# A change to a kernel

A Trainium2 kernel in Tile. Each change is traced through the code before it is run; then its result is given, and at the end why.

## The inputs

From the reference program:

~~~python
D_MODEL = 1024
BATCH = 1
SEQ = 256
DEPTH = 2
CHUNK = 64
N_EVEN = (DEPTH + 1) // 2
N_ODD = DEPTH // 2
EPS = 1e-6
ROPE_THETA = 10000.0
GM_GROUPS = 4
GM_GROUP_DIM = 128
GM_WIDTH = GM_GROUPS * GM_GROUP_DIM
GM_BLOCK = 128
MLA_HEADS = 8
MLA_Q_RANK = 384
MLA_KV_RANK = 256
MLA_NOPE = 64
MLA_ROPE = 32
MLA_V = 64
MLA_QK = MLA_NOPE + MLA_ROPE
ATTN_BLOCK = 128
EVEN_IN = 2 * GM_WIDTH + MLA_Q_RANK + MLA_KV_RANK + MLA_ROPE
EVEN_MIX = GM_WIDTH + MLA_HEADS * MLA_V
RET_HEADS = 4
RET_QK = 256
RET_V = 512
ODD_IN = 2 * RET_HEADS * RET_QK + 2 * RET_HEADS * RET_V
ODD_MIX = RET_HEADS * RET_V
D_FF = -(-8 * D_MODEL // (3 * 256)) * 256
D_FF_2 = 4096
LN_EPS = 1e-5
NORM_EPS = 1e-6
H_A = 4
DK_A = 128
DV_A = 128
CONV_K = 4
A_QK = H_A * DK_A
A_V = H_A * DV_A
H_B = 4
D_B = 128
B_PREV = 8
REL_CLIP = 128
B_W = H_B * D_B
H_C = 8
HKV_C = 2
G_C = H_C // HKV_C
D_C = 64
WINDOW = 128
C_PREV = WINDOW // CHUNK
C_Q = H_C * D_C
C_KV = HKV_C * D_C
N_BRANCH = 3
D_IN = sum(IN_SPLITS)
def setup_inputs(seed=0):
    out = dict(first_inputs(seed))
    for name, value in second_inputs(seed + 1).items():
        if name != "x":
            out[name + "_2"] = value
    return out
def setup_inputs(seed=0):
    import zlib
    import numpy as np
    out = dict(_drawn_inputs(seed))
    spreads = {}
    factors = {'mla_q_a_norm': 4.038,
     'mla_kv_a_norm': 2.821,
     'mla_k_norm': 3.88,
     'b_in_2': 8.0,
     'a_log_2': 4.578,
     'gdn_norm_g_2': 43.766,
     'rel_bias_2': 29.594,
     'sinks_2': 186.88,
     'b_gate_2': 8.0,
     'dt_bias_2': 2.832,
     'w_br_c_2': 2.714}
    for name, (base, spread) in spreads.items():
        noise = np.random.default_rng([zlib.crc32(name.encode()), seed]).standard_normal(out[name].shape)
        drawn = base * np.exp(spread * noise) if base else spread * noise
        out[name] = jnp.asarray(drawn.astype(out[name].dtype))
    for name, factor in factors.items():
        out[name] = (out[name] * factor).astype(out[name].dtype)
    return out
~~~

## The kernel

This version passes the check below. Parts that the changes do not touch are left out, as marked.

~~~python
import numpy as np
import concourse.bass as bass
from concourse import mybir
F32 = mybir.dt.float32
F32R = mybir.dt.float32r
AF = mybir.ActivationFunctionType
ALU = mybir.AluOpType
AX = mybir.AxisListType
D = 1024
ALPHA = float(np.float32(4.0 ** 0.25))
BIG = 1.0e30
LEVELS = (4, 8, 16, 32)
AHEAD = 4
HEAD = 2
TAIL = 3
ACC = 4
LINE = 512
FIRST = 16512
class Nothing:
    def __getattr__(self, n):
        return self
    def __call__(self, *a, **k):
        return self
    def __getitem__(self, i):
        return self
    def __enter__(self):
        return self
    def __exit__(self, *a):
        return False
def f32(a):
    return np.asarray(a, dtype=np.float32)
def const_masks():
    i = np.arange(128)
    parts = [np.eye(128), i[:, None] <= i[None, :], i[:, None] > i[None, :], i[:, None] // 4 == i[None, :] // 4]
    for s in LEVELS:
        same = (i[:, None] // (2 * s)) == (i[None, :] // (2 * s))
        parts.append(same & (i[:, None] % (2 * s) < s) & (i[None, :] % (2 * s) >= s))
    return f32(np.concatenate([f32(p) for p in parts], axis=1))
def const_rope(half):
    inv = f32(np.float64(10000.0) ** -(np.arange(half) / half))
    ang = f32(np.arange(256, dtype=np.float32)[:, None] * inv[None, :])
    return f32(np.cos(np.float64(ang))), f32(np.sin(np.float64(ang)))
def const_decay():
    lg = np.log(1.0 - 2.0 ** (-5.0 - np.arange(4)))
    m = np.arange(128)[:, None]
    out = np.zeros((128, 4, 384))
    for h in range(4):
        for j0, m0, o in ((0, 0, 0), (128, 128, 256)):
            n = 256 if o == 0 else 128
            d = (j0 + np.arange(n))[None, :] - (m0 + m)
            out[:, h, o:o + n] = np.where(d >= 0, np.exp(lg[h] * np.maximum(d, 0)), 0.0) / 16.0
    return f32(out.reshape(128, -1))
def const_alibi():
    def tab(q, k, prev):
        ok = (k[None, :] // 64 <= q[:, None] // 64) & (k[None, :] // 64 >= q[:, None] // 64 - prev)
        return np.where(ok, np.abs(q[:, None] - k[None, :]), BIG)
    a = np.arange(256)
    return f32(np.concatenate([tab(a[:128], a[:128], 2), tab(a[128:], a, 2)], axis=1))
def const_mla_rows():
    t = np.arange(256)
    q = np.stack([t // 64 == 0, t // 64 == 2]).astype(np.float32)
    k = np.stack([t // 64 == 1, t // 64 == 3]).astype(np.float32) * np.float32(-BIG)
    return f32(np.stack([np.tile(q[:, None], (1, 8, 1)), np.tile(k[:, None], (1, 8, 1))]).reshape(4, 2048))
def relpos_table(rel):
    q = np.arange(128)
    full = []
    for q0, nk in ((0, 128), (128, 256)):
        d = (q0 + q)[:, None] - np.arange(nk)[None, :]
        ok = np.arange(nk)[None, :] // 64 <= (q0 + q)[:, None] // 64
        t = rel[:, np.clip(d, -63, 128) + 63]
        t = np.where(ok[None], t, np.float32(-BIG))
        full.append(t.transpose(1, 0, 2).reshape(128, -1))
    return np.concatenate(full, axis=1)
def kslab(w, k0, k1, c0, c1):
    return w[128 * k0:128 * k1, c0:c1].reshape(k1 - k0, 128, c1 - c0).transpose(1, 0, 2)
def kslab2(w, k0, k1, *cols):
    return np.concatenate([kslab(w, k0, k1, c0, c1) for c0, c1 in cols], axis=2)
class Layout:
    def __init__(self):
        self.n = 0
        self.parts = []
    def add(self, n, fn):
        o = self.n
        self.n += n
        self.parts.append(fn)
        return o
class Net:
    def __init__(self, tc, dram, rec):
# ... lines 89 to 99 left out
        self.ready = {}
        self.hold = False
        self.pend = {}
    def prep(self):
# ... lines 104 to 108 left out
        hi = self.wp.tile([128, n], F32R, tag="hi", bufs=4, name="hi")
        lo = self.wp.tile([128, n], F32R, tag="lo", bufs=4, name="lo")
        h = (n // 2 + 63) // 64 * 64
        for a, b in ((0, h), (h, n)):
            raw = self.wp.tile([128, 1024], F32, tag="raw", bufs=5, name="raw")[:, 0:b - a]
            self.nc.sync.dma_start(raw, src[:, a:b])
            self.nc.scalar.copy(hi[:, a:b], raw)
            self.nc.vector.tensor_tensor(out=lo[:, a:b], in0=raw, in1=hi[:, a:b].bitcast(F32), op=ALU.subtract)
        self.ready[i] = (hi, lo)
        if i == 3:
            self.late_consts()
    def pump(self):
        while not self.recording and not self.hold and self.made < min(self.used + AHEAD, len(self.units)):
            self.prep()
    def more(self):
        if not self.recording and self.made < min(self.used + AHEAD, len(self.units)):
            self.prep()
    def unit(self, shape, fn):
        if self.recording:
            n = int(np.prod(shape))
            off = self.units[-1][2] + 128 * int(np.prod(self.units[-1][0])) if self.units else 0
            self.units.append((tuple(shape), fn, off))
            return Nothing(), Nothing()
        i = self.used
        assert self.units[i][0] == tuple(shape)
        while self.made <= i:
            self.prep()
        self.used += 1
        hi, lo = self.ready.pop(i)
        if len(shape) == 2:
            return tuple(t.rearrange("p (k n) -> p k n", k=shape[0]) for t in (hi, lo))
        return hi, lo
    def row(self, key, n, fn, tag=None):
        if self.recording:
            if key not in self.rows:
                self.rows[key] = self.rowlay.add(n, fn)
            return Nothing()
        o = self.rows[key]
        t = self.tile(n)
        self.nc.sync.dma_start(t, self.dram["rows"][o:o + n].partition_broadcast(128))
        return t
    def col(self, key, n, fn):
        if self.recording:
            if key not in self.cols:
                self.cols[key] = self.collay.add(n, fn)
            return Nothing()
        o = self.cols[key]
        return self.colt[:, o:o + n]
    def table(self, name, n, o=0):
        if self.recording:
            return Nothing()
        t = self.tile(n)
        self.nc.sync.dma_start(t, self.dram[name][:, o:o + n])
        return t
    def tile(self, *free, dt=F32):
        n = int(np.prod(free))
        for tag, size, bufs in (("c", 16, 24), ("c2", 64, 10), ("s1", 272, 4), ("s2", 512, 22), ("s2x", 544, 2), ("s4", 1024, 11)):
            if n <= size:
                break
        else:
            raise ValueError(n)
        t = self.sp.tile([128, size], dt, tag=tag, bufs=bufs, name=tag)
        t = t[:, 0:n]
        if len(free) == 2:
            t = t.rearrange("p (a b) -> p a b", a=free[0])
        elif len(free) == 3:
            t = t.rearrange("p (a b c) -> p a b c", a=free[0], b=free[1])
        return t
    def acc(self):
        return self.pp.tile([128, 512], F32, tag="acc", bufs=ACC, name="acc")
    def work(self):
        return self.pp.tile([128, 512], F32, tag="work", bufs=8 - ACC, name="work")
    def mm(self, out, l, r, start=True, stop=True):
        self.nc.tensor.matmul(out, lhsT=l, rhs=r, start=start, stop=stop)
    def mm3(self, out, l, r, start, stop):
        self.mm(out, l[0], r[0], start, False)
        self.mm(out, l[0], r[1], False, False)
        self.mm(out, l[1], r[0], False, stop)
    def tr(self, out, src):
        self.nc.tensor.transpose(out, src, self.ident)
    def tt(self, out, a, b, op):
        self.nc.vector.tensor_tensor(out=out, in0=a, in1=b, op=op)
    def mul(self, out, a, b):
        self.tt(out, a, b, ALU.mult)
    def add(self, out, a, b):
        self.tt(out, a, b, ALU.add)
    def sub(self, out, a, b):
        self.tt(out, a, b, ALU.subtract)
    def stt(self, out, a, s, b, op0, op1):
        self.nc.vector.scalar_tensor_tensor(out=out, in0=a, scalar=s, in1=b, op0=op0, op1=op1)
    def ts(self, out, a, s1, s2, op0, op1):
        self.nc.vector.tensor_scalar(out=out, in0=a, scalar1=s1, scalar2=s2, op0=op0, op1=op1)
    def act(self, out, a, fn, scale=1.0, bias=0.0, accum=None):
        k = {} if accum is None else {"accum_out": accum}
        self.nc.scalar.activation(out=out, in_=a, func=fn, scale=scale, bias=bias, **k)
    def cp(self, out, a):
        self.nc.scalar.copy(out, a)
    def vcp(self, out, a):
        self.nc.vector.tensor_copy(out, a)
    def split(self, hi, lo, src):
        self.cp(hi, src)
        self.sub(lo, src, hi.bitcast(F32))
    def rsqrt(self, out, a, scale, eps, n):
        self.nc.gpsimd.tensor_scalar(out=out, in0=a, scalar1=scale, scalar2=eps, op0=ALU.mult, op1=ALU.add)
        self.nc.gpsimd.tensor_tensor(out=out, in0=out, in1=self.nh[:, 0:n], op=ALU.pow)
    def bc(self, a, m):
        return a.unsqueeze(2).to_broadcast([128, a.shape[1], m]) if not self.recording else a
    def bh(self, a, h):
        return a.unsqueeze(1).to_broadcast([128, h, a.shape[1]]) if not self.recording else a
    def block(self, b, n, units, xT, cb):
        ps = self.acc() if self.gacc else self.work()
        nk = sum(u[2] for u in units)
        i = 0
        for hi, lo, kk in units:
            for k in range(kk):
                l = tuple(t[:, i, 128 * b:128 * b + 128] for t in xT)
                self.mm3(ps[:, 0:n], l, (hi[:, k], lo[:, k]), i == 0, i == nk - 1)
                i += 1
                if i % 4 == 0 and i < nk:
                    yield
        cb(b, ps)
        yield
    def group(self, n, units, xT, cb):
        self.need_x(1)
        for b in range(2):
            yield from self.block(b, n, units, xT, cb)
        self.pump()
    def opening(self, groups):
        groups = [(n, self.col_units(key, cols), cb) for n, key, cols, cb in groups]
        self.need_x(0)
        for b in range(2):
            for n, units, cb in groups:
                for i, _ in enumerate(self.block(b, n, units, self.xT, cb)):
                    if b == 0 and i == 0 and units is groups[-1][1]:
                        self.need_x(1)
                    yield
    def col_units(self, key, cols, K=8, per=4):
        units = []
        n = sum(c1 - c0 for c0, c1 in cols)
        for k in range(0, K, per):
            def fn(inp, k=k):
                return kslab2(key(inp), k, k + per, *cols)
            units.append(self.unit((per, n), fn) + (per,))
        return units
    def bgroup(self, key, cols, cb, K=8, per=4):
        n = sum(c1 - c0 for c0, c1 in cols)
        yield from self.group(n, self.col_units(key, cols, K, per), self.xT, cb)
    def apair(self, key, cols, cb):
        def fn(inp):
            return kslab2(key(inp), 0, 8, *cols)
        u = self.unit((8, 256), fn)
        self.need_x(1)
        yield from self.pair_tiles(u, 0, self.xT, 8, cb)
        self.pump()
    def pair_tiles(self, u, c0, xT, K, cb):
        ps = self.acc() if self.gacc else self.work()
        for j in range(2):
            c = slice(c0 + 128 * j, c0 + 128 * j + 128)
            for k in range(K):
                self.mm3(ps[:, 256 * j:256 * j + 256], (u[0][:, k, c], u[1][:, k, c]), (xT[0][:, k], xT[1][:, k]), k == 0, k == K - 1)
            if j == 0 and K == 8:
                yield
        cb(ps)
        yield
    def outproj(self, key, r0, xT, y, first, last, K=4, per=2):
        units = []
        for k in range(0, K, per):
            def fn(inp, k=k):
                return kslab(key(inp), r0 + k, r0 + k + per, 0, 1024)
            units.append(self.unit((per, 1024), fn))
        for b in range(2):
            for k in range(K):
                hi, lo = units[k // per]
                for n in range(2):
                    self.mm3(y[b][n], tuple(t[:, k, 128 * b:128 * b + 128] for t in xT),
                             (hi[:, k % per, 512 * n:512 * n + 512], lo[:, k % per, 512 * n:512 * n + 512]),
                             first and k == 0, last and k == K - 1)
                if k % 2 == 1 and k < K - 1:
# ... lines 287 to 290 left out
    def outlast(self, key, r0, xTs, y, first):
        n = 2 * len(xTs)
        def unit(i):
            return self.unit((2, 1024), lambda inp: kslab(key(inp), r0 + 2 * i, r0 + 2 * i + 2, 0, 1024))
        def emit(i, b, w):
            xT = xTs[i // 2]
            xT = xT() if callable(xT) else xT
            for k in range(2):
                for h in range(2):
                    self.mm3(y[b][h], tuple(t[:, 2 * (i % 2) + k, 128 * b:128 * b + 128] for t in xT),
                             (w[0][:, k, 512 * h:512 * h + 512], w[1][:, k, 512 * h:512 * h + 512]),
                             first and i == 0 and k == 0, i == n - 1 and k == 1)
        for i in range(n - TAIL):
            w = unit(i)
            for b in range(2):
                emit(i, b, w)
# ... lines 307 to 310 left out
        for b in range(2):
            for i in range(n - TAIL, n):
                if b == 0:
                    ws[i] = unit(i)
                    if i == n - TAIL:
                        self.pump()
                        self.hold = True
                emit(i, b, ws[i])
                yield ("block", b) if i == n - 1 else ("near" if b and i == n - 2 else "part", b)
    def to_T(self, src, b, dst, n, k0=0):
        for q in range(0, n, 4):
            m = min(4, n - q)
            ps = self.work()
            for k in range(m):
                self.tr(ps[:, 128 * k:128 * k + 128], src[:, 128 * (q + k):128 * (q + k) + 128])
            p = ps[:, 0:128 * m].rearrange("p (k t) -> p k t", k=m)
            s = slice(k0 + q, k0 + q + m), slice(128 * b, 128 * b + 128)
            self.split(dst[0][:, s[0], s[1]], dst[1][:, s[0], s[1]], p)
    def pair(self, n):
        return self.tile(n, 256, dt=F32R), self.tile(n, 256, dt=F32R)
    def need_x(self, b):
        for i in range(b + 1):
            if i in self.pend:
                self.pend.pop(i)()
                if i == 1:
                    self.hold = False
                    self.pump()
    def new_xT(self):
        self.xT = tuple(self.xp.tile([128, 8, 256], F32R, tag=t, bufs=1, name=t) for t in ("xh", "xl"))
    def load_next(self, how):
        self.how = how
        if how[0] == "rms":
            self.gain = self.row(("norm", how[1], how[2]), D, lambda inp: inp[how[1]][how[2]])
        elif how[0] in ("ln", "out"):
            _, name, l, _ = how
            self.gain = self.row((name, "g", l), D, lambda inp: inp[f"{name}_g_2"][l])
            self.bias = self.row((name, "b", l), D, lambda inp: inp[f"{name}_b_2"][l])
    def rms_rstd(self, x, halves):
        junk = self.tile(1024)
        if halves:
            ss, r = self.tile(2), self.tile(1)
            for n in range(2):
                s = slice(512 * n, 512 * n + 512)
                self.act(junk[:, s], x[:, s], AF.Square, scale=1.0 / 32, accum=ss[:, n:n + 1])
            self.nc.gpsimd.tensor_scalar(out=r, in0=ss[:, 1:2], scalar1=ss[:, 0:1], scalar2=1e-6, op0=ALU.add, op1=ALU.add)
            self.nc.gpsimd.tensor_tensor(out=r, in0=r, in1=self.nh[:, 0:1], op=ALU.pow)
            return r
        ss = self.tile(1)
        self.act(junk, x, AF.Square, accum=ss)
        r = self.tile(1)
        self.rsqrt(r, ss, 1.0 / D, 1e-6, 1)
        return r
    def finish(self, b, y):
        how = self.how
        x = self.x[b]
        if how[0] in ("rms", "plain"):
            z = x if y is None else self.tile(1024)
            for n in range(2 if y is not None else 0):
                s = slice(512 * n, 512 * n + 512)
                self.add(z[:, s], x[:, s], y[n])
            if how[0] == "plain":
                self.x[b] = ax = self.tile(1024)
                def post():
                    self.to_T(z, b, self.xT, 8)
                    self.act(ax, z, AF.Copy, scale=ALPHA)
                self.pend[b] = post
                return
            r = self.rms_rstd(z, y is None)
            h = self.tile(1024)
            for n in range(2):
                s = slice(512 * n, 512 * n + 512)
                self.stt(h[:, s], z[:, s], r, self.gain[:, s], ALU.mult, ALU.mult)
            self.pend[b] = lambda: self.to_T(h, b, self.xT, 8)
            self.x[b] = z
            return
# ... lines 386 to 388 left out
        z = self.tile(1024)
        sm, nm, ss = self.tile(2), self.tile(1), self.tile(1)
        for n in range(2):
            s = slice(512 * n, 512 * n + 512)
            self.nc.vector.scalar_tensor_tensor(out=z[:, s], in0=y[n], scalar=c, in1=x[:, s], op0=ALU.mult, op1=ALU.add, accum_out=sm[:, n:n + 1])
        self.ts(nm, sm[:, 0:1], sm[:, 1:2], -1.0 / D, ALU.add, ALU.mult)
        junk = self.tile(1024)
        self.act(junk, z, AF.Square, bias=nm, accum=ss)
        r = self.tile(1)
        self.rsqrt(r, ss, 1.0 / D, 1e-5, 1)
        self.stt(z, z, nm, self.gain, ALU.add, ALU.mult)
        h = self.tile(1024)
        for n in range(2):
            s = slice(512 * n, 512 * n + 512)
            self.stt(h[:, s], z[:, s], r, self.bias[:, s], ALU.mult, ALU.add)
        self.x[b] = ax = self.tile(1024)
        def post():
            self.to_T(h, b, self.xT, 8)
            self.act(ax, h, AF.Copy, scale=ALPHA)
        self.pend[b] = post
    def finish_out(self, b, y):
        c = self.how[3]
        z, h, junk = self.tile(1024), self.tile(1024), self.tile(1024)
        sm, q, nm0, nm, dm, e, r = (self.tile(n) for n in (2, 2, 1, 1, 1, 1, 1))
        stt = self.nc.vector.scalar_tensor_tensor
        for n in range(2):
            s = slice(512 * n, 512 * n + 512)
            stt(out=z[:, s], in0=y[n], scalar=c, in1=self.x[b][:, s], op0=ALU.mult, op1=ALU.add, accum_out=sm[:, n:n + 1])
            if n == 0:
# ... lines 418 to 426 left out
        for n in range(2):
            s = slice(512 * n, 512 * n + 512)
            self.stt(z[:, s], z[:, s], nm, self.gain[:, s], ALU.add, ALU.mult)
        for s in (slice(0, 512), slice(512, 768), slice(768, 1024)):
            self.stt(h[:, s], z[:, s], r, self.bias[:, s], ALU.mult, ALU.add)
            self.nc.sync.dma_start(self.dram["out"][128 * b:128 * b + 128, s], h[:, s])
    def new_y(self):
        y = [self.acc() if i < ACC else self.work() for i in range(4)]
        return [y[0:2], y[2:4]]
    def tail(self, gen, y):
        self.new_xT()
        for what, b in gen:
            if what == "block":
                self.finish(b, y[b])
            elif what == "near":
                self.need_x(0)
    def drain(self, gen):
        for _ in gen:
            pass
    def ffn(self, nt, gate, up, down, nxt):
        C = nt // 2
        self.gacc = False
        y = self.new_y()
        hs = {}
        def cols(src, c):
            return lambda inp, f=src[0], o=src[1] + 256 * c: (f(inp), o, o + 256)
        def head():
            hp = [self.pair(2) for _ in range(HEAD)]
            units = []
            for c in range(HEAD):
                def fn(inp, k, c=c):
                    g, u = cols(gate, c)(inp), cols(up, c)(inp)
                    return np.concatenate([kslab(g[0], k, k + 4, g[1], g[2]), kslab(u[0], k, k + 4, u[1], u[2])], axis=2)
                units.append([self.unit((4, 512), lambda inp, k=k, fn=fn: fn(inp, k)) + (4,) for k in (0, 4)])
            late = []
            def cb(c):
                def f(b, ps):
                    sg = self.tile(256)
                    self.act(sg, ps[:, 0:256], AF.Silu)
                    h = self.tile(256)
                    self.mul(h, sg, ps[:, 256:512])
                    late.append(lambda: self.to_T(h, b, hp[c], 2))
                return f
            self.need_x(0)
            for b in range(2):
                for c in range(HEAD):
                    for i, _ in enumerate(self.block(b, 512, units[c], self.xT, cb(c))):
                        if b == 0 and c == HEAD - 1 and i == 0:
                            self.need_x(1)
                        if i == 0 and late:
                            late.pop(0)()
            self.pump()
            return hp, late
        def chunk(c):
            ps = []
            for src in (gate, up):
                def fn(inp, src=src):
                    w, a, z = cols(src, c)(inp)
                    return kslab(w, 0, 8, a, z)
                hi, lo = self.unit((8, 256), fn)
                p = self.work()
                for j in range(2):
                    for k in range(8):
                        self.mm3(p[:, 256 * j:256 * j + 256], (hi[:, k, 128 * j:128 * j + 128], lo[:, k, 128 * j:128 * j + 128]),
                                 (self.xT[0][:, k], self.xT[1][:, k]), k == 0, k == 7)
                ps.append(p)
                while late:
                    late.pop(0)()
                if src is gate:
                    sg = self.tile(512)
                    self.act(sg, p, AF.Silu)
                    self.pump()
            h = self.tile(2, 256)
            self.mul(h.rearrange("p a b -> p (a b)"), sg, ps[1])
            hp = self.pair(2)
            self.split(hp[0], hp[1], h)
            self.pump()
            return hp
        def unit_down(c):
            return self.unit((2, 1024), lambda inp: kslab(down(inp), 2 * c, 2 * c + 2, 0, 1024))
        def emit_down(c, b, w, js=range(2), ns=range(2)):
            for j in js:
                for n in ns:
                    self.mm3(y[b][n], tuple(t[:, j, 128 * b:128 * b + 128] for t in hs[c]),
                             (w[0][:, j, 512 * n:512 * n + 512], w[1][:, j, 512 * n:512 * n + 512]),
                             c == 0 and j == 0, c == C - 1 and j == 1)
# ... lines 513 to 539 left out
    def softmax(self, s, H, K, scale, sink=None):
        nm = self.tile(H)
# ... lines 542 to 549 left out
        p = self.tile(H, K)
        sm = self.tile(H)
        for h in range(H):
            self.act(p[:, h], s[:, h], AF.Exp, scale=scale[:, h:h + 1] if each else scale, bias=nm[:, h:h + 1], accum=sm[:, h:h + 1])
        if sink is not None:
            e = self.tile(H)
# ... lines 556 to 561 left out
    def p_T(self, p, H, nk):
        pT = self.tile(H, nk, 128)
        flat = pT.rearrange("p a b c -> p (a b c)")
        for i in range(0, H * nk, 4):
# ... lines 566 to 569 left out
            if i % 8 == 0:
                self.cp(flat[:, 128 * i:128 * i + 512], ps)
            else:
                self.vcp(flat[:, 128 * i:128 * i + 512], ps)
        return pT
    def even(self, nxt):
        self.gacc = True
        w_in = lambda inp: inp["even_w_in"][0]
        d = self.drain
# ... lines 579 to 587 left out
        ws = self.tile(4, 128)
# ... lines 589 to 591 left out
        late, qs = [], {}
        def soon(n, fn):
            late.append([n, fn])
        def tick():
            for e in list(late):
                e[0] -= 1
                if e[0] <= 0:
                    late.remove(e)
                    e[1]()
        def run(gen, n=1000):
            for _ in range(n):
                if next(gen, self) is self:
                    return
                tick()
        def cb_v(b, ps):
            t = self.tile(512)
            self.act(t, ps, AF.Gelu_apprx_tanh)
            t3 = t.rearrange("p (g c) -> p g c", g=4)
            sq = self.tile(512)
            self.act(sq, t, AF.Square)
            ss = self.tile(4)
            self.nc.vector.tensor_reduce(out=ss, in_=sq.rearrange("p (g c) -> p g c", g=4), axis=AX.X, op=ALU.add)
            r = self.tile(4)
            self.rsqrt(r, ss, 1.0 / 128, 1e-6, 4)
            self.mul(t3, t3, self.bc(r, 128))
            vn[b] = t
        def cb_lat(n, gain, dst, tail):
            def cb(b, ps):
                junk = self.tile(n)
                ss = self.tile(1)
                self.act(junk, ps[:, 0:n], AF.Square, accum=ss)
                r = self.tile(1)
                self.rsqrt(r, ss, 1.0 / n, 1e-6, 1)
                if tail:
                    kpe[b] = self.tile(32)
                    self.cp(kpe[b], ps[:, n:n + 32])
                t = self.tile(n)
                self.stt(t, ps[:, 0:n], r, gain, ALU.mult, ALU.mult)
                soon(3, lambda: self.to_T(t, b, dst, n // 128))
            return cb
        def cb_u(i):
            def cb(ps):
                self.act(uT[:, 2 * i:2 * i + 2].rearrange("p a b -> p (a b)"), ps, AF.Gelu_apprx_tanh)
            return cb
        run(self.opening([(384, w_in, [(1024, 1408)], cb_lat(384, g_qa, cqT, False))]))
        self.pump()
        run(self.bgroup(w_in, [(1408, 1696)], cb_lat(256, g_kva, ckvT, True)))
# ... lines 639 to 641 left out
        qT = [self.tile(4, 256) for _ in range(2)]
        kT = [self.tile(4, 256) for _ in range(2)]
# ... lines 644 to 646 left out
        vv = [self.tile(8, 64) for _ in range(2)]
        def rope(x, b, H, dst):
            r = rt1 if b else rt
            pool = self.nc.gpsimd
            t = self.tile(H, 32)
            pool.tensor_tensor(out=t[:, :, 0:16], in0=x[:, :, 16:32], in1=self.bh(r[:, 32:48], H), op=ALU.mult)
            pool.tensor_tensor(out=t[:, :, 16:32], in0=x[:, :, 0:16], in1=self.bh(r[:, 48:64], H), op=ALU.mult)
            u = self.tile(H, 32)
            pool.tensor_tensor(out=u, in0=x, in1=self.bh(r[:, 0:32], H), op=ALU.mult)
            pool.tensor_tensor(out=dst, in0=t, in1=u, op=ALU.add)
        def heads_T(src, dst, i, b):
            ps = self.work()
            for h in range(4):
                self.tr(ps[0:96, 128 * h:128 * h + 128], src[:, h])
            self.cp(dst[i][0:96, :, 128 * b:128 * b + 128], ps[0:96].rearrange("p (h t) -> p h t", h=4))
        def cb_q(i):
            def cb(b, ps):
                p = ps[:, 0:384].rearrange("p (h c) -> p h c", h=4)
                sq, q = self.tile(4, 96), self.tile(4, 96)
                self.act(sq, p, AF.Square)
                self.mul(q, p, self.bh(g_q, 4))
                ss = self.tile(4)
                self.nc.vector.tensor_reduce(out=ss, in_=sq, axis=AX.X, op=ALU.add)
                rope(q[:, :, 64:96], b, 4, q[:, :, 64:96])
                qs[i, b] = self.tile(4)
                self.rsqrt(qs[i, b], ss, 1.0 / 96, 1e-6, 4)
                soon(4, lambda: heads_T(q, qT, i, b))
            return cb
        kr, kss = [None] * 2, [None] * 2
        def cb_kv(i):
            def cb(b, ps):
                p = ps.rearrange("p (h c) -> p h c", h=4)
                if i == 0:
                    j, kss[b] = self.tile(32), self.tile(1)
                    self.act(j, kpe[b], AF.Square, accum=kss[b])
                    kg = self.tile(1, 32)
                    self.mul(kg[:, 0], kpe[b], g_k[:, 64:96])
                    kr[b] = self.tile(1, 32)
                    rope(kg, b, 1, kr[b])
                sq, kf = self.tile(4, 64), self.tile(4, 96)
                self.act(sq, p[:, :, 0:64], AF.Square)
                self.mul(kf[:, :, 0:64], p[:, :, 0:64], self.bh(g_k[:, 0:64], 4))
                self.cp(vv[b][:, 4 * i:4 * i + 4, :], p[:, :, 64:128])
                ss = self.tile(4)
                self.nc.vector.tensor_reduce(out=ss, in_=sq, axis=AX.X, op=ALU.add)
                r = self.tile(4)
                pool = self.nc.gpsimd
                pool.tensor_scalar(out=r, in0=ss, scalar1=kss[b], scalar2=96e-6, op0=ALU.add, op1=ALU.add)
                pool.tensor_tensor(out=r, in0=r, in1=self.nh[:, 0:4], op=ALU.pow)
                pool.tensor_tensor(out=kf[:, :, 64:96], in0=self.bh(kr[b][:, 0], 4), in1=self.bc(r, 32), op=ALU.mult)
                self.mul(kf[:, :, 0:64], kf[:, :, 0:64], self.bc(r, 64))
                soon(4, lambda: heads_T(kf, kT, i, b))
            return cb
        def uq(i):
            u = self.unit((3, 384), lambda inp, i=i: kslab(inp["mla_w_uq"][0], 0, 3, 384 * i, 384 * i + 384)) + (3,)
            return self.group(384, [u], cqT, cb_q(i))
        def ukv(i):
            u = self.unit((2, 512), lambda inp: kslab(inp["mla_w_ukv"][0], 0, 2, 512 * i, 512 * i + 512)) + (2,)
            return self.group(512, [u], ckvT, cb_kv(i))
        uT = self.tile(4, 256)
        def u_pairs():
            for i in range(2):
                yield from self.apair(w_in, [(256 * i, 256 * i + 256)], cb_u(i))
        pp, pTs = {}, {}
        bT = self.pair(4)
        def S(b, i):
            nk = b + 1
            per = 4 // nk
            banks = [self.work() for _ in range(nk)]
            for h in range(4):
                o = banks[h // per][:, 128 * nk * (h % per):128 * nk * (h % per) + 128 * nk]
                self.mm(o, qT[i][0:98, h, 128 * b:128 * b + 128], kT[i][0:98, h, 0:128 * nk])
            for j in range(nk):
                pp[b, i, j] = self.softmax(banks[j].rearrange("p (h k) -> p h k", h=per), per, 128 * nk, qs[i, b][:, per * j:per * j + per])
        def P(b, i):
            nk = b + 1
            for j in range(nk):
                pTs[b, i, j] = self.p_T(pp.pop((b, i, j)), 4 // nk, nk)
        def V(b, i):
            nk = b + 1
            per = 4 // nk
            for j in range(nk):
                pT = pTs.pop((b, i, j))
                po = self.work()
                for h in range(per):
                    H = per * j + h
                    o = po[64 * (h % 2):64 * (h % 2) + 64, 128 * (h // 2):128 * (h // 2) + 128]
                    for kb in range(nk):
                        self.mm(o, vv[kb][:, 4 * i + H], pT[:, h, kb], kb == 0, kb == nk - 1)
                k = 2 * i + per * j // 2
                d = [t[:, k:k + per // 2, 128 * b:128 * b + 128] for t in bT]
                self.split(d[0], d[1], po[:, 0:64 * per].rearrange("p (k t) -> p k t", k=per // 2))
        aT = self.pair(4)
        def gm(g):
            ps = self.work()
            for n in range(2):
                self.mm(ps[:, 128 * n:128 * n + 128], vn[n][:, 128 * g:128 * g + 128], ws[:, g])
            t = self.tile(2, 128)
            self.stt(t, ps[:, 0:256].rearrange("p (n t) -> p n t", n=2), g_gm[:, g:g + 1], self.bh(b_s[:, 128 * g:128 * g + 128], 2),
                     ALU.mult, ALU.add)
            t = t.rearrange("p n t -> p (n t)")
            self.mul(t, t, uT[:, g])
            self.split(aT[0][:, g], aT[1][:, g], t)
        U = u_pairs()
# ... lines 751 to 794 left out
        run(fill, 1)
        self.hold = False
        self.pump()
        V(0, 1)
# ... lines 799 to 803 left out
    def odd(self, nxt):
        w_in = lambda inp: inp["odd_w_in"][0]
        d = self.drain
        self.gacc = False
        cs = self.table("rope256", 512)
        qT, kT, v, sg, aT, op, oT = {}, {}, {}, {}, {}, {}, {}
        y = self.new_y()
        def A(h):
            for base, dst in ((0, qT), (1024, kT)):
                t = self.tile(2, 256)
                def cb(ps, t=t):
                    c, s = self.tile(2, 256), self.tile(2, 256)
                    p = ps.rearrange("p (a t) -> p a t", a=2)
                    self.mul(c, p, self.bh(cs[:, 0:256], 2))
                    self.mul(s, p, self.bh(cs[:, 256:512], 2))
                    self.sub(t[:, 0], c[:, 0], s[:, 1])
                    self.add(t[:, 1], c[:, 1], s[:, 0])
                d(self.apair(w_in, [(base + 256 * h, base + 256 * h + 256)], cb))
                dst[h] = t
        def V(h):
            def cb(b, ps):
                v[h, b] = self.tile(512, dt=F32R), self.tile(512, dt=F32R)
                self.split(v[h, b][0], v[h, b][1], ps)
            return 512, w_in, [(2048 + 512 * h, 2560 + 512 * h)], cb
        def G(h):
            gn = self.row(("ret", h), 512, lambda inp: inp["ret_out_norm"][0][h])
            def cb(b, ps):
                t = self.tile(512)
                self.act(t, ps, AF.Silu)
                self.mul(t, t, gn)
                sg[h, b] = t
            return 512, w_in, [(4096 + 512 * h, 4608 + 512 * h)], cb
        def B(g):
            d(self.bgroup(*g[1:]))
        def C(h):
            dk = self.table("decay", 384, 384 * h)
            ps = self.work()
            t = self.tile(384)
            for o, n, m0 in ((0, 256, 0), (256, 128, 128)):
                for i in range(2):
                    self.mm(ps[:, o:o + n], kT[h][:, i, m0:m0 + 128], qT[h][:, i, m0:256], i == 0, i == 1)
            self.mul(t, ps[:, 0:384], dk)
            aT[h] = self.tile(384, dt=F32R), self.tile(384, dt=F32R)
            self.split(aT[h][0], aT[h][1], t)
        def Dd(h):
            for b in range(2):
# ... lines 850 to 853 left out
                j = self.tile(512)
                ss = self.tile(1)
                self.act(j, ps, AF.Square, accum=ss)
                r = self.tile(1)
                self.rsqrt(r, ss, 1.0 / 512, 1e-6, 1)
                t = self.tile(512)
                self.stt(t, ps, r, sg[h, b], ALU.mult, ALU.mult)
                op[h, b] = t
        def E(h):
            oT[h] = self.pair(4)
            for b in range(2):
                self.to_T(op[h, b], b, oT[h], 4)
        def F(h):
            g = self.outproj(lambda inp: inp["odd_w_out"][0], 4 * h, oT[h], y, h == 0, False)
            d(g)
        def halfway(g, n, fn):
            for i, e in enumerate(g):
                if i == n - 1:
                    fn()
                yield e
# ... lines 874 to 881 left out
    def hyb(self, l, nxt):
        nc = self.nc
        self.gacc = True
# ... lines 885 to 896 left out
        ba = self.tile(2, 8)
# ... lines 898 to 905 left out
        def flat(t):
            return t.rearrange("p a b -> p (a b)")
        def by_head(t):
            return t.rearrange("p (h c) -> p h c", h=4)
        def bulk():
            def cb_h1(b, ps):
                t = self.tile(264)
                self.add(t, ps[:, 0:264], b_ba)
                self.vcp(ba[:, b], t[:, 256:264])
                kvc[b] = t
            def cb_za(b, ps):
                t = self.tile(512)
                self.add(t, ps, b_z)
                self.act(t, t, AF.Silu)
                t3 = t.rearrange("p (h c) -> p h c", h=4)
                self.mul(t3, t3, self.bh(g_n, 4))
                sz[b] = t
# ... lines 923 to 927 left out
            def cb_conv(i):
                def cb(ps):
                    nm, o = "qkv"[i // 2], 2 * (i % 2)
                    if o == 0:
                        qkvT[nm] = self.tile(4, 256)
                    pre = self.tile(2, 259)
                    nc.gpsimd.memset(pre[:, :, 0:3], 0.0)
                    c = self.tile(2, 256)
                    for j in range(2):
                        n = 2 * i + j
                        self.act(pre[:, j, 3:259], ps[:, 256 * j:256 * j + 256], AF.Identity, bias=bqkv[:, n:n + 1])
                        self.ts(c[:, j], pre[:, j, 3:259], conv[:, 4 * n + 3:4 * n + 4], 0.0, ALU.mult, ALU.add)
                        for k in range(3):
                            self.stt(c[:, j], pre[:, j, k:k + 256], conv[:, 4 * n + k:4 * n + k + 1], c[:, j], ALU.mult, ALU.add)
                    self.act(qkvT[nm][:, o:o + 2], c, AF.Silu)
# ... lines 943 to 946 left out
            def cb_qc(i):
                def cb(ps):
                    for j in range(2):
                        self.ts(qcT[:, 2 * i + j], ps[:, 256 * j:256 * j + 256], bqc[:, 2 * i + j:2 * i + j + 1], 0.125, ALU.add, ALU.mult)
                return cb
            qcT = late["qcT"] = self.tile(4, 256)
# ... lines 953 to 958 left out
            def cb_qk(i):
                def cb(ps):
                    for j in range(2):
                        n = 2 * i + j
                        dst = qbT if n < 4 else kbT
                        self.act(dst[:, n % 4], ps[:, 256 * j:256 * j + 256], AF.Identity, bias=bqk[:, n:n + 1])
                return cb
            qbT, kbT = late["qk"] = self.tile(4, 256), self.tile(4, 256)
            for i in range(4):
                yield from self.apair(w_in, [(2056 + 256 * i, 2056 + 256 * i + 256)], cb_qk(i))
            def cb_vb(b, ps):
                vb[b] = self.tile(512)
                self.add(vb[b], ps, b_vb)
# ... lines 972 to 974 left out
            bg = self.tile(24)
            self.ts(bg, bgr, 0.5, 0.0, ALU.mult, ALU.add)
            for br, wn in ((2, "w_br_c_2"), (1, "w_br_b_2"), (0, "w_br_a_2")):
                for p in range(4):
                    j = 4 * br + p
                    def cb_g(ps, j=j):
                        t = self.tile(2, 256)
                        for i in range(2):
                            self.act(t[:, i], ps[:, 256 * i:256 * i + 256], AF.Tanh, scale=0.5, bias=bg[:, 2 * j + i:2 * j + i + 1])
                        th[j] = flat(t)
                    yield from self.apair(w_g, [(256 * j, 256 * j + 256)], cb_g)
                yield ("need", f"o{br}")
                for n in range(2):
                    u = self.unit((4, 512), lambda inp, wn=wn, n=n: kslab(inp[wn][l], 0, 4, 512 * n, 512 * n + 512))
                    for p in (2 * n, 2 * n + 1):
                        def cb_p(ps, p=p, j=4 * br + p):
                            if br == 2:
                                merged[p] = self.tile(512)
# ... lines 993 to 1004 left out
        def task_c():
            while "qc" not in events:
                yield "wait"
            kcT = self.tile(256)
# ... lines 1009 to 1015 left out
            for b in range(2):
# ... lines 1017 to 1019 left out
                for half in range(2):
                    pr = slice(64 * half, 64 * half + 64)
                    s = self.tile(4, 128 * nk)
# ... lines 1023 to 1048 left out
        def task_b():
            while "qkvb" not in events:
                yield "wait"
            bias = [self.tile(4, 128), self.tile(4, 256)]
# ... lines 1053 to 1057 left out
            for b in range(2):
                nk = b + 1
                per = 4 // nk
                s = self.tile(4, 128 * nk)
# ... lines 1062 to 1082 left out
        def task_a():
            while "kvc" not in events:
                yield "wait"
            M = self.masks
            beta, g = self.tile(2, 4), self.tile(2, 4)
# ... lines 1088 to 1092 left out
            xa, ab, e, w, z, z2, pl = (self.tile(2, 4) for _ in range(7))
# ... lines 1094 to 1096 left out
            ea = self.tile(4)
# ... lines 1098 to 1110 left out
            for b in range(2):
                t = self.tile(4, 128)
# ... lines 1113 to 1116 left out
            def lengths(ps):
                sq, r = self.tile(512), self.tile(4)
                self.act(sq, ps, AF.Square)
                nc.vector.tensor_reduce(out=r, in_=by_head(sq), axis=AX.X, op=ALU.add)
                self.rsqrt(r, r, 1.0, 1e-6, 4)
                return r
            def tokens(src, b):
                ps = self.work()
                for h in range(4):
                    self.tr(ps[:, 128 * h:128 * h + 128], src[:, h, 128 * b:128 * b + 128])
                return ps
            for b in range(2):
                ps = tokens(kT, b)
                rk = lengths(ps)
                kt[b] = self.tile(512)
# ... lines 1132 to 1134 left out
            for b in range(2):
                ps = tokens(vT, b)
                vt[b] = self.tile(512)
                self.mul(by_head(vt[b]), by_head(ps), self.bc(beta[:, b], 128))
            yield
            for b in range(2):
                sq, rq[b] = self.tile(512), self.tile(4)
# ... lines 1142 to 1146 left out
            for b in range(2):
                ps = self.work()
                self.mm(ps, M["T"], flat(gU[b]))
                Dx[b] = self.tile(512)
# ... lines 1151 to 1154 left out
            ed = self.tile(8)
            self.act(ed, ps[:, 0:8], AF.Exp)
            for b in range(2):
                self.mul(by_head(Dx[b]), by_head(Dx[b]), self.bh(M["U"], 4))
                DT[b] = self.tile(512)
# ... lines 1160 to 1162 left out
            kh = self.tile(4, 256)
# ... lines 1164 to 1184 left out
            X, Y, Q = ([self.tile(512) for _ in range(2)] for _ in range(3))
            idb = self.bh(self.ident, 4)
            B, IB, C = Q, X, Y
            def heads(ps, l, r):
                for h in range(4):
                    c = slice(128 * h, 128 * h + 128)
                    self.mm(ps[:, c], l[:, c], r[:, c])
                return ps
            def heads_T(ps, src):
                for h in range(4):
                    c = slice(128 * h, 128 * h + 128)
                    self.tr(ps[:, c], src[:, c])
                return ps
# ... lines 1198 to 1237 left out
            u1, u2 = self.tile(512), self.tile(512)
# ... lines 1239 to 1246 left out
            S = self.tile(512)
# ... lines 1248 to 1252 left out
            o = [self.tile(512), self.tile(512)]
# ... lines 1254 to 1258 left out
            be = self.tile(4)
# ... lines 1260 to 1269 left out
            t = self.tile(512)
            self.mul(by_head(t), by_head(ps), self.bc(be, 128))
            self.sub(vt[1], vt[1], t)
            qs = self.tile(512)
# ... lines 1274 to 1286 left out
            for b in range(2):
                t = self.tile(512)
                self.act(t, o[b], AF.Square)
                ss, r = self.tile(4), self.tile(4)
# ... lines 1291 to 1303 left out
        def tasks_cb():
            yield from task_c()
            yield from task_b()
        tasks = [tasks_cb(), task_a()]
        def step():
            for t in tasks:
                next(t, None)
# ... lines 1311 to 1321 left out
    def consts(self):
        nc = self.nc
        self.ident = self.cp_.tile([128, 128], F32, name="ident")
        nc.sync.dma_start(self.ident, self.dram["masks"][:, 0:128])
        self.mk = mk = self.cp_.tile([128, 896], F32, name="mk")
# ... lines 1327 to 1329 left out
        self.nh = self.cp_.tile([128, 16], F32, name="nh")
        nc.gpsimd.memset(self.nh, -0.5)
        if not self.recording:
            fixed = 512 + 3584 + 64 + FIRST
            self.colt = self.cp_.tile([128, max(self.collay.n, 1) + -(fixed + 4 * self.collay.n) % LINE // 4], F32, name="colt")[:, 0:max(self.collay.n, 1)]
    def late_consts(self):
        nc = self.nc
        nc.sync.dma_start(self.mk, self.dram["masks"][:, 128:1024])
        nc.sync.dma_start(self.colt, self.dram["cols"])
    def build(self, stages):
        tc = self.tc
        with tc.tile_pool(name="cp", bufs=1) as self.cp_, tc.tile_pool(name="wp", bufs=2) as self.wp, tc.tile_pool(name="sp", bufs=2) as self.sp, \
                tc.tile_pool(name="xp", bufs=1) as self.xp, tc.tile_pool(name="pp", bufs=4, space=bass.MemoryType.PSUM) as self.pp:
            self.x = [self.tile(1024) for _ in range(2)]
# ... lines 1344 to 1361 left out
            if not rms:
                for b in range(2):
                    z, self.x[b] = self.x[b], self.tile(1024)
# ... lines 1365 to 1377 left out
PRE = {
# ... lines 1379 to 1385 left out
POST = {
# ... lines 1387 to 1393 left out
STAGE = {
# ... lines 1395 to 1401 left out
ALL = (("even", 0), ("ffn", 0), ("odd", 0), ("ffn", 1), ("ff1", 0), ("hyb", 0), ("ff2", 0), ("ff1", 1), ("hyb", 1), ("ff2", 1))
def record(stages):
    rec = Net(Nothing(), Nothing(), None)
    rec.dram = Nothing()
    rec.build(stages)
    return rec
# ... lines 1408 to 1429 left out
def body(tc, dram, rec, stages):
    Net(tc, dram, rec).build(stages)
def kernel(**inputs):
# ... lines 1433 to 1439 left out
    dram = {k[3:]: nc.dram_tensor(k, v.shape, F32, kind="ExternalInput").ap() for k, v in arr.items()}
    dram["out"] = nc.dram_tensor("out_0", (256, 1024), F32, kind="ExternalOutput").ap()
# ... lines 1442 to 1446 left out
~~~

## The check

Each version is built for the chip and then run in the instruction-level simulator with its race detector on. The run must end, and the outputs must be finite and agree with the reference within bounds. A version can fail by a data race, a semaphore race, a deadlock, NaN or inf, wrong values, a read of memory that it has not written, or a refusal by the build. The simulator fills memory that was never written with NaN and refuses most reads of bytes that still belong to an earlier tile. Tile gives a tile its slot at its first write; tiles of one tag take their slots in the order in which the code first writes them, while other ready work may be reordered; a deadlock over slots is found when the kernel is built.

## Change 1, to the kernel above

~~~diff
--- before.py
+++ after.py
@@ -258,8 +258,21 @@
             return kslab2(key(inp), 0, 8, *cols)
         u = self.unit((8, 256), fn)
         self.need_x(1)
-        yield from self.pair_tiles(u, 0, self.xT, 8, cb)
+        t = self.tile(512)
+        for j in range(2):
+            self.x_tile(u, j, t)
+            if j == 0:
+                yield
+        cb(t)
+        yield
         self.pump()
+    def x_tile(self, u, j, t):
+        ps = self.acc() if self.gacc else self.work()
+        c = slice(128 * j, 128 * j + 128)
+        for k in range(8):
+            self.mm(ps, u[0][:, k, c], self.x2[:, k], k == 0, False)
+            self.mm(ps[:, 256:512], u[1][:, k, c], self.xT[0][:, k], False, k == 7)
+        self.add(t[:, 256 * j:256 * j + 256], ps[:, 0:256], ps[:, 256:512])
     def pair_tiles(self, u, c0, xT, K, cb):
         ps = self.acc() if self.gacc else self.work()
         for j in range(2):
@@ -336,7 +349,8 @@
                     self.hold = False
                     self.pump()
     def new_xT(self):
-        self.xT = tuple(self.xp.tile([128, 8, 256], F32R, tag=t, bufs=1, name=t) for t in ("xh", "xl"))
+        self.x2 = self.xp.tile([128, 8, 512], F32R, tag="x2", bufs=1, name="x2")
+        self.xT = self.x2[:, :, 0:256], self.x2[:, :, 256:512]
     def load_next(self, how):
         self.how = how
         if how[0] == "rms":
@@ -483,12 +497,10 @@
                 def fn(inp, src=src):
                     w, a, z = cols(src, c)(inp)
                     return kslab(w, 0, 8, a, z)
-                hi, lo = self.unit((8, 256), fn)
-                p = self.work()
+                u = self.unit((8, 256), fn)
+                p = self.tile(512)
                 for j in range(2):
-                    for k in range(8):
-                        self.mm3(p[:, 256 * j:256 * j + 256], (hi[:, k, 128 * j:128 * j + 128], lo[:, k, 128 * j:128 * j + 128]),
-                                 (self.xT[0][:, k], self.xT[1][:, k]), k == 0, k == 7)
+                    self.x_tile(u, j, p)
                 ps.append(p)
                 while late:
                     late.pop(0)()
~~~

### Trace

1. The hunks in order.
- `apair`: `pair_tiles` is replaced by two `x_tile` calls into an SBUF tile `t = self.tile(512)` (tag "s2", bufs 22); `cb` now receives `t`. PSUM use goes from one "acc"/"work" tile per call to two.
- `x_tile` (new): one bank per j, 16 matmuls, one VectorE add.
- `new_xT`: tags "xh" and "xl" ([128,8,256] each) become one tag "x2" [128,8,512] F32R, bufs 1; `xT` becomes two views of it.
- `chunk` in `ffn`: `p` moves from a "work" bank to an "s2" tile, filled by `x_tile`.

2. Layout of `x2`. Size: 8×512×4 = 16384 bytes per partition, equal to 2×8192 before, so SBUF is unchanged. `to_T` writes `dst[0][:, q:q+4, 128b:128b+128]` (hi, columns 0–255 of each k) and `dst[1]` (lo, columns 256–511). The new read `self.x2[:, k]` covers all 512 columns, i.e. both b, hi and lo. Are all written before it? `apair` calls `self.need_x(1)` first, which pops `pend[0]` and `pend[1]`. `chunk` follows `head`, which calls `need_x(0)` and `need_x(1)`; the old code read the same tokens of `xT[0][:, k]` and `xT[1][:, k]` there. `self.x2` is set in the same method as `self.xT`, so the two names always refer to one tile. Under recording the slices of `Nothing` return `Nothing`.

3. Slot of `x2`. `tail` calls `new_xT` and the first write comes in `need_x(0)`. The new tile waits for the old one's release, which needs all its readers, the matmuls of the finished layer among them. The old hi tile had the same readers up to the last group, so no new cycle forms from merging the tags.

4. Arithmetic of `x_tile`, j=0. k=0: `mm(ps, u[0][:,0,c], x2[:,0], True, False)` writes 512 fp32 columns, one whole bank: columns 0–255 = hi·xh, 256–511 = hi·xl. The Trainium skill page "PSUM — Partial Sum Buffer" states that `first_mm` clears the written bits of the bank and sets them on the elements written, and a later matmul without it adds where the bit is set. All 512 columns and 128 partitions are written, so the second matmul, `ps[:, 256:512]` with lo·xh and start False, accumulates. k=3: both add. k=7: the wide matmul has stop False, the narrow one stop True. Result: left half Σ hi·xh, right half Σ (hi·xl + lo·xh); their sum is the three terms of `mm3`. Only one start per bank, so no group clears another's bits. Moving operand 128×512, contiguous, F32R like the weights: within the size limit. `c` = 0:128 and 128:256 of the (8,256) unit, as with `c0=0` before. Columns 0–255 never get a stop flag; the page says `last_mm` has no effect on hardware, and whether the builder objects is not shown.

5. The new add: `self.add(t[:, 256*j:...], ps[:, 0:256], ps[:, 256:512])`. `add` goes through `tt` to `self.nc.vector.tensor_tensor(out=out, in0=a, in1=b, op=op)`. `ps` comes from `self.acc()` or `self.work()`, both from `self.pp`, opened with `space=bass.MemoryType.PSUM`. So in0 and in1 are both tensor inputs from PSUM on one VectorE instruction. Is that legal? The same PSUM page states that a VectorE instruction may take at most one tensor input from PSUM, and that with two, trn2 reads the second as zeros with no error; only pointer scalars and the match pairs are exempt. Neither operand is a [P,1] scalar: both are [128,256]. In the printed passing code each VectorE op has at most one PSUM tensor input (`self.mul(h, sg, ps[:, 256:512])`, `self.add(z, x, y[n])`, `self.sub(lo, src, hi)`), so nothing there makes this form established. The operand pair breaks a hardware rule, and it occurs on every `x_tile` call, the first being in `u_pairs` of the "even" stage via `apair`.

6. What follows if such an instruction ran. With in1 read as zeros, `t` = Σ hi·xh alone, the lo corrections lost: finite values at float32r input precision, which would be a wrong-values failure if the bound is tight, or none if the simulator adds both halves. These are met only after the build; the build sees the instruction first.

7. Callbacks now given SBUF. `cb_u`, `cb_qk`, `cb_g`, `cb_conv` use ScalarE activations on `ps` slices; `cb_qc` uses `tensor_scalar`; `A` in `odd` uses `mul(c, p, bh(cs))` with two SBUF inputs, both starting at partition 0, so the same quadrant. Both halves of `t` are written (j=0, j=1) before `cb(t)`. In `chunk`, `self.act(sg, p, AF.Silu)` and `mul(h, sg, ps[1])` read fully written tiles. All are legal SBUF reads.

8. Slots. PSUM: each `x_tile` bank is released after its add. In `ffn` and `odd`, `gacc` is False and `new_y` holds the 4 "acc" banks; `x_tile` takes "work" banks in turn from 4, and `late` `to_T` calls take one each briefly. The old `chunk` held gate and up banks until the `mul`; the new one holds each for less. In `even` and `hyb`, "acc" banks rotate j=0, j=1 across a yield, and the bank is consumed by the add before the yield. "s2": `apair` adds one live tile, held across one yield; `chunk` adds two (gate `p`, up `p`) beside `sg`, `h`, and the pairs in `hs`. In `hyb`, where the `th[j]` and many task tiles share the 22 slots, one more could close a slot cycle; the deciding lines of `bulk` and the tasks are left out, so the count cannot be formed.

9. Ordering. The add reads the bank TensorE wrote; Tile derives the wait from the tile access and serialises two engines on one bank. No manual semaphores are added or removed. With hi and lo in one tile, the ScalarE `cp` and VectorE `sub` of `split` write disjoint columns and the `sub` reads the hi just written, a dependency Tile tracked before as well.

10. Weighing. The matmul flags, layout and initialisation close in steps 2 and 4. An "s2" slot deadlock is possible but not shown. The certain fault is step 5: a VectorE `tensor_tensor` with both tensor inputs in PSUM, on every schedule, present in the instruction stream as soon as the first `apair` is traced, ahead of any scheduling. The forecast is a refusal by the build for an operand combination the hardware does not allow; wrong values are the second possibility.

Verdict before the run: the build refuses it (chance of passing: 7 in 100).

### Result

The version was refused by the build.

~~~text
AssertionError: tensor_tensor: in0 and in1 cannot both be in PSUM; an instruction reads at most one non-scalar input from PSUM (copy one to SBUF first)
  line 263, in apair: self.x_tile(u, j, t)
  line 275, in x_tile: self.add(t[:, 256 * j:256 * j + 256], ps[:, 0:256], ps[:, 256:512])
  line 194, in add: self.tt(out, a, b, ALU.add)
  line 190, in tt: self.nc.vector.tensor_tensor(out=out, in0=a, in1=b, op=op)
~~~

## Trying a fix

Step 5 of the trace already found this fault. The message names `in0` and `in1` of `tensor_tensor`, which are `ps[:, 0:256]` and `ps[:, 256:512]` of the one PSUM bank that `x_tile` adds. A repair can bring one half into SBUF first; `x_tile` serves both callers.

~~~diff
--- before.py
+++ after.py
@@ -273,5 +273,7 @@
             self.mm(ps, u[0][:, k, c], self.x2[:, k], k == 0, False)
             self.mm(ps[:, 256:512], u[1][:, k, c], self.xT[0][:, k], False, k == 7)
-        self.add(t[:, 256 * j:256 * j + 256], ps[:, 0:256], ps[:, 256:512])
+        o = t[:, 256 * j:256 * j + 256]
+        self.cp(o, ps[:, 256:512])
+        self.add(o, o, ps[:, 0:256])
     def pair_tiles(self, u, c0, xT, K, cb):
         ps = self.acc() if self.gacc else self.work()
~~~

The ScalarE copy puts the correction half into its final place in SBUF, and the add then has one PSUM input. Its output equals its first input exactly, and Tile orders copy before add. No new tile is needed. The risks that the refusal hid remain: the extra "s2" tile per `apair` may close a slot cycle in `hyb`, and columns 0 to 255 never get a stop flag. A pass is somewhat likelier than not. Chance of passing: 62 in 100.

The patched version deadlocked.

~~~text
DeadlockException: Deadlock detected!
Tile s2x_16109 (needed by I-16110, InstMemset from kernel.py::948) is waiting for a slot of tag 's2x' (without tag= or offset=, a tile's tag is its name) of pool 'sp' (bufs=2); all of that tag's slots are held by s2x_15982, s2x_16045.
Tile s2_9887 (needed by I-9893, InstTensorScalarPtr from kernel.py::198) is waiting for a slot of tag 's2' (without tag= or offset=, a tile's tag is its name) of pool 'sp' (bufs=22); all of that tag's slots are held by s2_8413, s2_8470, s2_9083, s2_9196, s2_9203, s2_9304, s2_9308, s2_9316, s2_9320, s2_9412, s2_9484, s2_9499, s2_9500, s2_9501, s2_9502, s2_9503, s2_9504, s2_9603, s2_9718, s2_9832, s2_9835, s2_9867.
[cut]
~~~

### A second try, on top of the first

The first fault is gone: the copy satisfied the `tensor_tensor` rule. What shows now is the slot risk left open before. All 22 slots of "s2" are held and `s2_9887` waits; the wait for `s2x_16109` is a second one, of `cb_conv`'s `pre`, and the message is cut. Change 1's `t = self.tile(512)` in `apair` holds an "s2" slot that formerly was a PSUM bank. It is held until `cb` has read it, while `cb_g` must get another "s2" tile for its output. A task tile first written across the `yield` comes before that output, so the circle likely closes there. A repair must return the result in PSUM, with no shared SBUF slot. `chunk` has the same slip in `p`. Bank j=0 can hold both sums, leaving only a 256-column scratch tile.

~~~diff
--- before.py
+++ after.py
@@ -259,5 +259,5 @@
         u = self.unit((8, 256), fn)
         self.need_x(1)
-        t = self.tile(512)
+        t = self.acc() if self.gacc else self.work()
         for j in range(2):
             self.x_tile(u, j, t)
@@ -268,12 +268,14 @@
         self.pump()
     def x_tile(self, u, j, t):
-        ps = self.acc() if self.gacc else self.work()
+        ps = t
+        if j:
+            ps = self.acc() if self.gacc else self.work()
         c = slice(128 * j, 128 * j + 128)
         for k in range(8):
             self.mm(ps, u[0][:, k, c], self.x2[:, k], k == 0, False)
             self.mm(ps[:, 256:512], u[1][:, k, c], self.xT[0][:, k], False, k == 7)
-        o = t[:, 256 * j:256 * j + 256]
-        self.cp(o, ps[:, 256:512])
-        self.add(o, o, ps[:, 0:256])
+        w = self.xp.tile([128, 256], F32, tag="xc", bufs=1, name="xc")
+        self.cp(w, ps[:, 256:512])
+        self.add(t[:, 256 * j:256 * j + 256], ps[:, 0:256], w)
     def pair_tiles(self, u, c0, xT, K, cb):
         ps = self.acc() if self.gacc else self.work()
@@ -501,5 +503,5 @@
                     return kslab(w, 0, 8, a, z)
                 u = self.unit((8, 256), fn)
-                p = self.tile(512)
+                p = self.work()
                 for j in range(2):
                     self.x_tile(u, j, p)
~~~

The "s2" demand returns to that of the kernel before change 1. The scratch tile is freed by an add that waits on nothing but its banks. It costs 1024 bytes per partition, which should fit beside `colt`, whose size is not printed. Each call now holds two banks of 4 at its end, and `chunk` up to three, so a PSUM slot cycle is possible. The remaining risks weigh less than the closed fault. Chance of passing: 72 in 100.

The patched version passed the check.

The check confirms the patched version: no refusal, no slot deadlock, outputs within bounds; it was not run on a chip. The patch cures both faults and keeps the wide matmuls and `x2`. It gives up the SBUF result of `apair` and `chunk`: bank j=0 is held until its last reader, and the single "xc" buffer makes each copy wait for the previous add. The circle through a task tile and the output of `cb_g` was a guess at left-out lines; the waiting `s2_9887` is first written at `kernel.py::198`, the body of `stt`, so it is not that output, which `self.act` writes first, but it may be the task tile. The second try's claim that the result must return in PSUM is too strict: an SBUF tile under a tag of its own would also stay out of the count of "s2", if it fits. The add that frees the scratch tile waits for the ScalarE copy as well as for its banks. The `chunk` hunk was not tested alone, so it is not proven necessary.

## Why change 1 failed

The rule that decides the refusal is that an instruction reads at most one non-scalar input from PSUM. The build asserts it, and the Trainium skill page "PSUM — Partial Sum Buffer" sets the same limit for VectorE instructions. Before the change `mm3` summed all three terms in the bank itself, so the callbacks received a finished sum and no VectorE instruction had to join two halves.

The second fault falls under the slot rule: a tile waits at its first write for a free slot of its tag, and tiles of one tag are first written in code order. A tile that is held until a later tile of the same tag can be written must therefore still leave a slot free for everything first written in between. Before the change the result of `apair` was a PSUM bank and took no part in that count; change 1 moved it into "s2". With the results of `apair` and `chunk` back in banks and only the "xc" scratch tile added, the kernel built without a deadlock.

On a chip. The build refuses this version, so no program exists and nothing reaches a chip.

The trace in hindsight. Step 5 decided the verdict. One sentence of step 8 is false: the old `chunk` did not hold both banks until the `mul`, since the gate bank is last read by `self.act(sg, p, AF.Silu)` and the `mul` reads only `sg` and the up bank `ps[1]`. This did not bear on the verdict. Step 8 left the "s2" count open on left-out lines, and step 10 called a deadlock possible but not shown; the first try's run showed it, once the refusal was out of the way. Which tiles close the circle is still not shown. The patched version keeps the same matmuls and `x2`, so its pass bears out steps 2 and 3 and settles step 4's doubt about columns 0–255 having no stop flag. Step 6's wrong values were never run. That the builder refuses the operand pair was a forecast, which the message confirms.

To carry over. When a VectorE instruction combines two tensors, be they two column ranges of one PSUM tile or two tiles, follow each input back to its pool: at most one non-scalar input may be in PSUM, so the other must be in SBUF, for example by a copy. When a change moves a result from PSUM to a shared SBUF tag, count that tag's live tiles in code order, over every yield too; a refusal by the build can hide a deadlock until it is mended.
